# A change to a kernel

A Trainium2 kernel in Tile. Each change is traced through the code before it is run; then its result is given, and at the end why.

## The inputs

From the reference program:

~~~python
D_MODEL = 1024
BATCH = 1
SEQ = 256
DEPTH = 2
CTX_LEN = 256
GRID_W = 64
N_HEADS = 8
Q_LORA = 384
KV_LORA = 256
QK_NOPE = 64
QK_ROPE = 32
V_DIM = 64
QK_DIM = QK_NOPE + QK_ROPE
ROPE_BASE = 10000.0
Q_BLOCK = 128
F_GROUPS = 4
F_GROUP_W = 128
F_WIDTH = F_GROUPS * F_GROUP_W
RNN_WIDTH = 512
RNN_HEADS = 8
RNN_BLOCK = RNN_WIDTH // RNN_HEADS
RNN_CONV = 4
LRU_C = 8.0
D_FF = 2816
FFN_CONV = 3
N_BRANCH = 3
N_MOD = 6
EPS = 1e-6
IN_SIZES = (Q_LORA, KV_LORA, QK_ROPE, F_WIDTH, RNN_WIDTH, RNN_WIDTH, N_BRANCH * D_MODEL)
D_IN = Q_LORA + KV_LORA + QK_ROPE + F_WIDTH + 2 * RNN_WIDTH + N_BRANCH * D_MODEL
kernel_name = 'hybrid_mla_fnet_rglru_prefix_dit'
_drawn_inputs = setup_inputs
def setup_inputs(seed: int = 0) -> dict:
    key = jax.random.key(seed)
    ks = jax.random.split(key, 40)
    f32 = jnp.float32
    L, D = DEPTH, D_MODEL
    def nrm(k, shape, scale):
        return jax.random.normal(k, shape, f32) * scale
    def gain(k, shape):
        return 1.0 + 0.02 * jax.random.normal(k, shape, f32)
    u = jax.random.uniform(ks[20], (L, 2, RNN_WIDTH), f32, 0.9, 0.999)
    s = u ** (1.0 / LRU_C)
    rg_lambda = jnp.log(s) - jnp.log1p(-s)
    return {
        'x': nrm(ks[0], (BATCH, SEQ, D), 1.0),
        'c': nrm(ks[1], (BATCH, D), 1.0),
        'ctx': nrm(ks[2], (BATCH, CTX_LEN, D), 1.0),
        'c_ctx': nrm(ks[3], (D,), 1.0),
        'w_ada': nrm(ks[4], (L, D, N_MOD * D), 0.02),
        'b_ada': nrm(ks[5], (L, N_MOD * D), 0.02),
        'norm_mix': gain(ks[6], (L, D)),
        'norm_ffn': gain(ks[7], (L, D)),
        'w_in': nrm(ks[8], (L, D, D_IN), D ** -0.5),
        'q_norm': gain(ks[9], (L, Q_LORA)),
        'kv_norm': gain(ks[10], (L, KV_LORA)),
        'w_uq': nrm(ks[11], (L, Q_LORA, N_HEADS, QK_DIM), Q_LORA ** -0.5),
        'w_ukv': nrm(ks[12], (L, KV_LORA, N_HEADS, QK_NOPE + V_DIM), KV_LORA ** -0.5),
        'w_o_attn': nrm(ks[13], (L, N_HEADS * V_DIM, D), (N_HEADS * V_DIM) ** -0.5),
        'w_o_fourier': nrm(ks[14], (L, F_WIDTH, D), F_WIDTH ** -0.5),
        'rnn_conv_w': nrm(ks[15], (L, RNN_CONV, RNN_WIDTH), RNN_CONV ** -0.5),
        'rnn_conv_b': nrm(ks[16], (L, RNN_WIDTH), 0.02),
        'rg_w_a': nrm(ks[17], (L, 2, RNN_HEADS, RNN_BLOCK, RNN_BLOCK), RNN_BLOCK ** -0.5),
        'rg_b_a': nrm(ks[18], (L, 2, RNN_WIDTH), 0.02),
        'rg_w_x': nrm(ks[19], (L, 2, RNN_HEADS, RNN_BLOCK, RNN_BLOCK), RNN_BLOCK ** -0.5),
        'rg_b_x': nrm(ks[21], (L, 2, RNN_WIDTH), 0.02),
        'rg_lambda': rg_lambda,
        'w_o_rnn': nrm(ks[22], (L, RNN_WIDTH, D), RNN_WIDTH ** -0.5),
        'w_out': nrm(ks[23], (L, D, D), D ** -0.5),
        'w_up': nrm(ks[24], (L, D, 2 * D_FF), D ** -0.5),
        'ffn_conv_w': nrm(ks[25], (L, FFN_CONV, 2 * D_FF), FFN_CONV ** -0.5),
        'ffn_conv_b': nrm(ks[26], (L, 2 * D_FF), 0.02),
        'w_down': nrm(ks[27], (L, D_FF, D), D_FF ** -0.5),
        'final_norm': gain(ks[28], (D,)),
    }
def setup_inputs(seed=0):
    import zlib
    import numpy as np
    out = dict(_drawn_inputs(seed))
    spreads = {}
    factors = {'norm_mix': 3.616,
     'norm_ffn': 5.232,
     'q_norm': 8.0,
     'kv_norm': 8.0,
     'rg_b_a': 8.0,
     'rg_b_x': 8.0,
     'ffn_conv_b': 5.361,
     'final_norm': 2.696}
    for name, (base, spread) in spreads.items():
        noise = np.random.default_rng([zlib.crc32(name.encode()), seed]).standard_normal(out[name].shape)
        drawn = base * np.exp(spread * noise) if base else spread * noise
        out[name] = __import__('jax').numpy.asarray(drawn.astype(out[name].dtype))
    for name, factor in factors.items():
        out[name] = (out[name] * factor).astype(out[name].dtype)
    return out
~~~

## The kernel

This version passes the check below. Parts that the changes do not touch are left out, as marked.

~~~python
import math
from contextlib import ExitStack, contextmanager
import numpy as np
import concourse.bass as bass
import concourse.tile as tile
from concourse import mybir
from concourse.masks import make_identity
from concourse._compat import with_exitstack
F32 = mybir.dt.float32
F32R = mybir.dt.float32r
AF = mybir.ActivationFunctionType
ALU = mybir.AluOpType
AX = mybir.AxisListType
P = 128
RATE = 0.5
ATT = dict(mm=3, sc=2, pt=1, pv=1)
AHEAD = 1
POOLJ = ()
CQ = 0
KP = 1
PRE = (0, 0)
FILLS = ({12: 1}, {2: 3, 6: 3})
D = 1024
SEQ = 256
CTX = 256
T = CTX + SEQ
DEPTH = 2
HEADS = 8
QL = 384
KVL = 256
NOPE = 64
ROPE = 32
VD = 64
HALF = SEQ // 2
GRID_W = 64
FG = 4
FW = 512
RNN = 512
DFF = 2816
NF = DFF // P
EPS = 1e-6
SCALE = (NOPE + ROPE) ** -0.5
C_CQ, C_CKV, C_KR, C_UF, C_UR, C_UG, C_GL = 0, 384, 640, 672, 1184, 1696, 2208
# ... lines 44 to 47 left out
    col = (pos % GRID_W).astype(np.float32)
# ... lines 49 to 65 left out
def backbone(ctx: ExitStack, tc: tile.TileContext, a: dict, out: bass.AP):
    nc = tc.nc
    const = ctx.enter_context(tc.tile_pool(name="const", bufs=1))
    par = ctx.enter_context(tc.tile_pool(name="par", bufs=2))
    small = ctx.enter_context(tc.tile_pool(name="small", bufs=4))
    wp = ctx.enter_context(tc.tile_pool(name="wp", bufs=3))
    count = [0]
    def nm(s):
        count[0] += 1
        return f"{s}_{count[0]}"
    where = {}
    def slot(s, tag="n", dtype=F32R, w=512):
        pool, bufs = where[tag]
        return pool.tile([P, w], dtype, tag=tag, name=nm(s), bufs=bufs)
    def pair(s, tag, w=512):
        return slot(s + "h", tag, w=w), slot(s + "l", tag, w=w)
    @contextmanager
    def phase(name, **tags):
        with tc.tile_pool(name=nm(name), bufs=1, reuse_waits="tile") as pool:
            was = {t: where.get(t) for t in tags}
            where.update({t: (pool, n) for t, n in tags.items()})
            yield
            where.update(was)
    bank_of = {}
    @contextmanager
    def banks(alias={}, **tags):
        with tc.tile_pool(name=nm("banks"), bufs=1, space=bass.MemoryType.PSUM, reuse_waits="tile") as pool:
            was = dict(bank_of)
            bank_of.update({t: (pool, t, n) for t, n in tags.items()})
            bank_of.update({t: (pool, u, tags[u]) for t, u in alias.items()})
            yield
            bank_of.clear()
            bank_of.update(was)
    def bank(s, tag=None):
        pool, t, n = bank_of[tag or s]
        return pool.tile([P, 512], F32, tag=t, name=nm(s), bufs=n)
    def mm(o, lhsT, rhs, start, stop):
        nc.tensor.matmul(o, lhsT, rhs, start=start, stop=stop)
    def gemm(o, parts):
        n = len(parts)
        for i, (wh, wl, xh, xl) in enumerate(parts):
            mm(o, wh, xh, i == 0, False)
            mm(o, wh, xl, False, False)
            mm(o, wl, xh, False, i == n - 1)
    def copy(eng, out, in_):
        if eng is nc.scalar:
            nc.scalar.copy(out, in_)
        else:
            eng.tensor_copy(out, in_)
    def split(hi, lo, src, lo_eng=None, hi_eng=None):
        copy(hi_eng or nc.scalar, hi, src)
        (lo_eng or nc.vector).tensor_tensor(lo, src, hi, op=ALU.subtract)
    def chunk(src, kt, c, tag="raw"):
        t = slot("raw", tag, F32, 2048)
        v = t[:, : kt * c].rearrange("p (k c) -> p k c", c=c)
        tc.keep_in_program_order(nc.sync.dma_start(v, src))
        return v
    def chain(*gens):
        for g in gens:
            yield from g
    ticks = []
    def load(src, kt, c):
        if ticks:
            ticks[0]()
        return chunk(src.rearrange("(k p) c -> p k c", p=P), kt, c)
    wmode = {"hi": [nc.scalar], "lo": [nc.vector], "n": 0}
    def wunit(kt, c):
        return [
            wp.tile([P, 1024], F32R, tag=t, name=nm(t))[:, : kt * c].rearrange("p (k c) -> p k c", c=c) for t in ("wh", "wl")
        ]
    def wsplit(h, lo, v):
        n = wmode["n"]
        split(h, lo, v, wmode["lo"][n % len(wmode["lo"])], wmode["hi"][n % len(wmode["hi"])])
    def unit(v):
        h, lo = wunit(v.shape[1], v.shape[2])
        wsplit(h, lo, v)
        wmode["n"] += 1
        return h, lo
    def columns(w, c0, c1):
        kt = w.shape[0] // P
        for c in range(c0, c1, 256):
            n = min(256, c1 - c)
            v = load(w[:, c : c + n], kt, n)
            for j in range(0, n, P):
                yield unit(v[:, :, j : j + P])
    def run(main, side=None, every=1):
        while True:
            left = side is not None and next(side, True) is None
            for _ in range(every):
                if next(main, True) is not None and not left:
                    return
    def zip_steps(*gens):
        for g in gens:
            yield from g
    ctx.enter_context(phase("all", h=16, n=3, s=2, acc=1, raw=3))
    ctx.enter_context(banks(dict(ss="e"), e=1))
    ident = const.tile([P, P], F32, tag="ident", name="ident")
    make_identity(nc, ident)
    ones = const.tile([P, P], F32, tag="ones", name="ones")
    nc.gpsimd.memset(ones, 1.0)
    eps = const.tile([P, 1], F32, tag="eps", name="eps")
    nc.gpsimd.memset(eps, EPS)
    crow = slot("crow", "s", F32)[0:16, 0:P]
    nc.sync.dma_start(crow[0:8, :], a["c_ctx"].rearrange("(r p) -> r p", p=P))
    nc.sync.dma_start(crow[8:16, :], a["c"].rearrange("b (r p) -> (b r) p", p=P))
    pc = bank("pc", "e")
    nc.tensor.transpose(pc[:, 0:16], crow, ident[0:16, 0:16])
    cvec = const.tile([P, 8, 32], F32, tag="cvec", name="cvec")
    nc.gpsimd.memset(cvec, 0.0)
    nc.scalar.activation(cvec[:, :, 0:2], pc[:, 0:16].rearrange("p (s k) -> p k s", s=2), AF.Silu)
    xr = [const.tile([P, T], F32, tag=f"xr{j}", name=f"xr{j}") for j in range(8)]
    def load_tokens():
        toks = [chunk(a[n][0].rearrange("(k p) c -> p k c", p=P), 2, D, "first") for n in ("ctx", "x")]
        for j in range(8):
            pt = bank("pt", "lat")
            for tt in range(4):
                nc.tensor.transpose(pt[:, tt * P : (tt + 1) * P], toks[tt // 2][:, tt % 2, j * P : (j + 1) * P], ident)
            copy((nc.vector, nc.scalar)[j % 2], xr[j], pt)
    def load_tables():
        for e in range(2):
            nc.gpsimd.dma_start(rope[e], a["rope"][e])
        nc.gpsimd.dma_start(s32[0], a["sel"])
    rope = [const.tile([P, T], F32, tag=f"rope{e}", name=f"rope{e}") for e in range(2)]
    s32 = []
    sel = const.tile([64, P], F32R, tag="sel", name="sel")
    def params(l, eng, tag="raw", w=2048):
        groups = [
            ("b_ada", a["b_ada"][l].rearrange("(r p) -> r p", p=P), 48),
            ("norm_mix", a["norm_mix"][l].rearrange("(r p) -> r p", p=P), 8),
            ("norm_ffn", a["norm_ffn"][l].rearrange("(r p) -> r p", p=P), 8),
            ("q_norm", a["q_norm"][l].rearrange("(r p) -> r p", p=P), 3),
# ... lines 197 to 204 left out
        fb = a["ffn_conv_b"][l].rearrange("(r p) -> r p", p=P)
        col = columns_of[l]
        packs = [groups[:2], groups[2:], [("fw01", fw[0:88], 88)], [("fw2", fw[88:132], 44), ("fb", fb, 44)]]
        rows4_all = slot("rows", tag, F32, w)
        rows4 = rows4_all[:, 0 : 4 * P].rearrange("p (i c) -> p i c", i=4)
        s32.append(rows4_all[0:64, 4 * P : 5 * P])
        def fetch(i):
            r = 0
            for name, src, k in packs[i]:
                eng.dma_start(rows4[r : r + k, i, :], src)
                r += k
        def spread_out(i):
            n = sum(g[2] for g in packs[i])
            pp = bank("pp", "e")
            tc.keep_in_program_order(nc.tensor.transpose(pp[:, 0:n], rows4[0:n, i, :], ident[0:n, 0:n]))
            cols = par.tile([P, n], F32, tag=f"cols{i}", name=nm("cols"))
            nc.vector.tensor_copy(cols, pp[:, 0:n])
            r = 0
            for name, src, k in packs[i]:
                col[name] = cols[:, r : r + k]
                r += k
        fetch(0)
        yield
        for i in range(1, 4):
            fetch(i)
        yield
        spread_out(0)
        yield
        for i in range(1, 4):
            spread_out(i)
        col["fw"] = [col["fw01"][:, 0:44], col["fw01"][:, 44:88], col["fw2"]]
        lam = col["lam"]
        sm = lambda s: small.tile([P, 8], F32, tag="sp", name=nm(s), bufs=8)
        neg = sm("neg")
# ... lines 239 to 243 left out
        d = sm("d")
        nc.vector.tensor_scalar(d, e, 2.0, None, op0=ALU.add)
        nc.vector.reciprocal(d, d)
        w = sm("w")
# ... lines 248 to 257 left out
        nc.vector.tensor_scalar(sp, neg, 0.0, None, op0=ALU.max)
        nc.vector.scalar_tensor_tensor(sp, acc, 2.0, sp, op0=ALU.mult, op1=ALU.add)
        cpos = par.tile([P, 8], F32, tag="cpos", name=nm("cpos"))
        nc.vector.tensor_scalar(cpos, sp, 8.0, None, op0=ALU.mult)
        cneg = par.tile([P, 8], F32, tag="cneg", name=nm("cneg"))
        nc.vector.tensor_scalar(cneg, sp, -8.0, None, op0=ALU.mult)
        col["cpos"], col["cneg"] = cpos, cneg
        yield
    def ada_steps(l, blk, col, res, tag="raw"):
        pa = bank("pa", "e")
        for k in range(8):
            v = chunk(a["w_ada"][l][k * P : (k + 1) * P, blk * 2048 : (blk + 1) * 2048].unsqueeze(1), 1, 2048, tag)
            for j in range(4):
                mm(pa[32 * j : 32 * j + 32, :], cvec[:, k, :], v[:, 0, 512 * j : 512 * (j + 1)], k == 0, k == 7)
            if k < 7:
                yield
        rows = slot("adar", "s", F32)
        nc.vector.tensor_copy(rows, pa)
        pt = bank("pt", "e")
        for q in range(4):
            nc.tensor.transpose(pt[:, q * P : (q + 1) * P], rows[:, q * P : (q + 1) * P], ident)
        view = pt.rearrange("p (q j r) -> p j q r", q=4, r=32)
        bias = col["b_ada"][:, blk * 16 : (blk + 1) * 16].rearrange("p (j q) -> p j q", q=4)
        for s in range(2):
            nc.vector.tensor_tensor(
                res[:, s, :].rearrange("p (j q) -> p j q", q=4), view[:, :, :, s], bias, op=ALU.add
            )
        yield
    def ada_half(l, blk, hf, col, res, tag):
        pa = bank("pa", "lat")[:, 0:256]
        w = a["w_ada"][l][:, blk * 2048 : (blk + 1) * 2048].rearrange("(i q p) (c f) -> p i q c f", p=P, q=2, c=2)
        for i in range(4):
            t = slot("raw", tag, F32, 2048).rearrange("p (q c f) -> p q c f", q=2, c=2)
            for q in range(2):
                tc.keep_in_program_order(nc.sync.dma_start(t[:, q], w[:, i, q, :, hf * 512 : (hf + 1) * 512]))
                for g in range(4):
                    c = slice((g % 2) * 256, (g % 2 + 1) * 256)
                    mm(pa[32 * g : 32 * g + 32, :], cvec[:, 2 * i + q, :], t[:, q, g // 2, c], i + q == 0, i + q == 4)
        yield
        rows = slot("adar", "s", F32)[:, 0:256]
        nc.scalar.copy(rows, pa)
        pt = bank("pt", "e")
        for q in range(2):
            nc.tensor.transpose(pt[:, q * P : (q + 1) * P], rows[:, q * P : (q + 1) * P], ident)
        view = pt[:, 0:256].rearrange("p (q c u r) -> p r c u q", q=2, c=2, u=2)
        split_cols = lambda x: x.rearrange("p (c h u q) -> p c h u q", c=2, h=2, u=2)[:, :, hf]
        bias = split_cols(col["b_ada"][:, blk * 16 : (blk + 1) * 16])
        for s in range(2):
            nc.vector.tensor_tensor(split_cols(res[:, s, :]), view[:, s], bias, op=ALU.add)
        yield
    def spread(steps, rate):
        n = [0.0]
        def tick():
            n[0] += rate
            while n[0] >= 1.0:
                n[0] -= 1.0
                next(steps, None)
        ticks[:] = [tick]
    def emit(steps, n=1 << 30):
        for _ in range(n):
            if next(steps, True):
                return
    def gains(scale, g, fs=(slice(0, 8),), t=None):
        if t is None:
            t = par.tile([P, 2, 8], F32, tag="gain", name=nm("gain"), bufs=2)
        for f in fs:
            gb = g[:, f].unsqueeze(1).to_broadcast([P, 2, f.stop - f.start])
            nc.vector.scalar_tensor_tensor(t[:, :, f], scale[:, :, f], 1.0, gb, op0=ALU.add, op1=ALU.mult)
        return t
    class SumSquares:
        def __init__(self, count, n, apart=1):
            self.summed, self.n, self.terms = count - apart, n, []
        def add(self, i, t, eng=nc.gpsimd, r=None):
            r = r or slice(0, self.n)
            apart = i - self.summed + 1
            if i == 0 or apart <= 0 or len(self.terms) == apart:
                sq = slot("sq", "s" if i else "acc", F32)
                if i == 0 or apart > 0:
                    self.terms.append(sq)
            else:
                sq = self.terms[apart]
            nc.scalar.activation(sq[:, r], t[:, r], AF.Square)
            if i > 0 and apart <= 0:
                eng.tensor_tensor(self.terms[0][:, r], self.terms[0][:, r], sq[:, r], op=ALU.add)
        def inv_rms(self, width, r=None):
# ... lines 343 to 349 left out
            r = small.tile([P, 4], F32, tag="r", name=nm("r"))[:, 0:ntt]
# ... lines 351 to 353 left out
            return r
        def inv_rms_rows(self, width, r=None):
            r = self.inv_rms(width, r)
            ntt = r.shape[1]
            rb = bank("rb")[:, 0 : ntt * P]
            for i in range(ntt):
                mm(rb[:, i * P : (i + 1) * P], r[:, i : i + 1].to_broadcast([P, P]), ident, True, True)
            return rb
    def modulate(j, h, r, rb, gain, shift):
        s, f = r.start // CTX, slot("hf", "n", F32)
        g, b = gain[:, s, j : j + 1], shift[:, s, j : j + 1]
        nc.vector.scalar_tensor_tensor(f[:, r], xr[j][:, r], g, rb, op0=ALU.mult, op1=ALU.mult)
        nc.scalar.activation(h[0][:, r], f[:, r], AF.Identity, bias=b)
        if j in POOLJ:
            nc.scalar.activation(f[:, r], f[:, r], AF.Identity, bias=b)
            nc.gpsimd.tensor_tensor(h[1][:, r], f[:, r], h[0][:, r], op=ALU.subtract)
        else:
            nc.vector.scalar_tensor_tensor(h[1][:, r], f[:, r], b, h[0][:, r], op0=ALU.add, op1=ALU.subtract)
    def streams(t0):
        return [slice(s * CTX, (s + 1) * CTX) for s in range(t0 // CTX, 2)]
    def modulated(hs, squares, t0, scale, col, shift, norm="norm_ffn"):
        rbs = []
        def emit_stream(r):
            rbs.append((r, squares.inv_rms_rows(D, slice(r.start - t0, r.stop - t0))))
            if r.stop == T:
                gain = gains(scale, col[norm])
                hs.extend(pair("h", "h") for _ in range(8))
                for r, rb in rbs:
                    for j, h in enumerate(hs):
                        modulate(j, h, r, rb, gain, shift)
        return emit_stream
    def normed(tiles, g, width, n, tag):
        sq = SumSquares(len(tiles), n)
        for i, t in enumerate(tiles):
            sq.add(i, t[:, 0:n], nc.vector)
        rb = sq.inv_rms_rows(width)
        res = []
        for i, t in enumerate(tiles):
            f = slot("nf", "n", F32)
            nc.vector.scalar_tensor_tensor(f[:, 0:n], t[:, 0:n], g[:, i : i + 1], rb, op0=ALU.mult, op1=ALU.mult)
            hi, lo = pair("n", tag, n)
            split(hi, lo, f[:, 0:n])
            res.append((hi, lo))
        return res
    def project(u, xs, r, parts=None, tag="mm"):
        hv, lv = u
        o = bank("proj", tag)[:, 0 : r.stop - r.start]
        for q in parts or [r]:
            oq = o[:, q.start - r.start : q.stop - r.start]
            gemm(oq, [(hv[:, k, :], lv[:, k, :], xs[k][0][:, q], xs[k][1][:, q]) for k in range(len(xs))])
        return o
    ALL = slice(0, T)
    def mixer(l, col, ada_cols, last, h, tiles_of, steps, squares, first, then, open_banks):
        t0 = CTX if last else 0
        W = T - t0
        NS = W // CTX
        X, Y = slice(t0, T), slice(0, W)
        w_in = a["w_in"][l]
        def latents():
            v2 = slot("raw", "raw", F32, 2048)[:, 0:1280].rearrange("p (k c) -> p k c", c=160)
            vs = []
            for half in range(2):
                r = slice(half * 512, (half + 1) * 512)
                vs.append(load(w_in[r, 0:512], 4, 512))
                nc.sync.dma_start(
                    v2[:, 4 * half : 4 * half + 4, :], w_in[r, 512:672].rearrange("(k p) c -> p k c", p=P)
                )
                yield
            parts = ((0, 0, P, ALL), (1, P, P, ALL), (0, P, 64, ALL), (2, 0, P, X), (2, P, P, X), (1, 0, P, X))
            os, us = [], []
            def units(half):
                uh, ul = wunit(4, 192)
                v = v2[:, 4 * half : 4 * half + 4, :]
                for d0, c0, w in ((0, 0, 160), (160, 144, 16), (176, 128, 16)):
                    wsplit(uh[:, :, d0 : d0 + w], ul[:, :, d0 : d0 + w], v[:, :, c0 : c0 + w])
                us[:] = [(uh, ul), unit(vs[half][:, :, 256:512]), unit(vs[half][:, :, 0:256])]
            def partial(half, i, q=None):
                ui, c0, m, r = parts[i]
                c, q = slice(c0, c0 + m), q or r
                o = os[i][:, q.start - r.start : q.stop - r.start]
                for k in range(4):
                    (hh, hl), first, end = h[4 * half + k], half == 0 and k == 0 and q.start == r.start, half == 1 and k == 3
                    mm(o, us[ui][0][:, k, c], hh[:, q], first, False)
                    mm(o, us[ui][0][:, k, c], hl[:, q], False, False)
                    mm(o, us[ui][1][:, k, c], hh[:, q], False, end)
            def evacuated(i, tag):
                t = slot("lr", tag, F32, parts[i][3].stop - parts[i][3].start)
                copy(nc.scalar, t, os[i])
                return t
            units(0)
            yield
            os[:] = [bank("lat")[0 : p[2], 0 : p[3].stop - p[3].start] for p in parts]
            tiles_of(0)
            yield
            tiles_of(1)
            for q in streams(0) if l else [ALL]:
                for i in range(6):
                    if q.start >= parts[i][3].start:
                        partial(0, i, q)
            yield
            units(1)
            for i in range(3):
                partial(1, i)
            ckv = [evacuated(1, "pt"), evacuated(0, "pt")]
            ckvn = normed(ckv, col["kv_norm"], KVL, T, "ckvn")
            pre = [value_weights(0)]
            for i in range(3, 6):
                partial(1, i)
            pre.append(query_weights(0))
            emit(steps, PRE[l])
            kf = slot("kf", "n", F32)
            nc.vector.tensor_tensor(kf[0:64, :], os[2], rope[1][0:64, :], op=ALU.mult)
            krh, krl = pair("kr", "pr")
            split(krh[0:64, :], krl[0:64, :], kf[0:64, :])
            o = bank("krot", "rb")
            mm(o, sel, krh[0:64, :], True, False)
            mm(o, sel, krl[0:64, :], False, True)
            keys = []
            for i in range(nkeys):
                two = []
                for e in range(2):
                    hi, lo = pair("k", "key")
                    r = slice(64, 128) if e == 0 else slice(0, 64)
                    if i == 0 or not KP:
                        split(hi[r, :], lo[r, :], o[r, :])
                    else:
                        for x, y in zip((hi, lo), keys[0][e]):
                            nc.gpsimd.tensor_copy(x[r, :], y[r, :])
                    two.append((hi, lo))
                keys.append(two)
            cq = [evacuated(i, "att") for i in (3, 4, 5)]
            lats.extend((cq, ckvn, keys, pre))
            yield
        def features(U, tag, where):
            for half in range(2):
                v = load(w_in[:, C_UF + half * 256 : C_UF + (half + 1) * 256], 8, 256)
# ... lines 490 to 506 left out
        def fourier(U):
# ... lines 508 to 516 left out
            def positions(two):
                o = bank("fa", "mg")
                for z, (g, s) in enumerate(two):
                    r = slice(g * P, (g + 1) * P)
                    gemm(
                        o[:, z * SEQ : (z + 1) * SEQ],
                        [(U[2 * s + k][0][:, r], U[2 * s + k][1][:, r], *dl[k]) for k in range(2)],
                    )
                ah, al = slot("ah", "hd"), slot("al", "gw")
                split(ah, al, o)
                return ah, al
# ... lines 528 to 555 left out
            return res
        def value_weights(hf):
            v = load(a["w_ukv"][l].rearrange("d h e -> d (h e)")[:, hf * 512 : (hf + 1) * 512], 2, 512)
            u = wunit(2, 512)
            v4, h4, l4 = [w.rearrange("p k (h e) -> p k h e", e=VD) for w in (v, *u)]
            for z in range(2):
                wsplit(h4[:, :, 4 * z : 4 * z + 4, :], l4[:, :, 4 * z : 4 * z + 4, :], v4[:, :, z::2, :])
            return u
        def query_weights(p):
            v = load(a["w_uq"][l].rearrange("d h e -> d (h e)")[:, p * 192 : (p + 1) * 192], 3, 192)
            u = wunit(3, 256)
            for d0, c0, w in (
                (0, 0, 96), (96, 80, 16), (112, 64, 16),
                (128, 160, 32), (160, 176, 16), (176, 160, 16), (192, 96, 64),
            ):
                wsplit(u[0][:, :, d0 : d0 + w], u[1][:, :, d0 : d0 + w], v[:, :, c0 : c0 + w])
            return u
        def attention(att, cq, ckvn, keys, pre, fill):
            vals, heads, cqn = {}, {}, []
            def values(hf, kvh, kvl):
                vals[hf] = []
                for tt in range(4):
                    r = slice(tt * P, (tt + 1) * P)
                    o = bank("v", "mm")[:, 0:256]
                    gemm(o, [(ckvn[k][0][:, r], ckvn[k][1][:, r], kvh[:, k, 256:], kvl[:, k, 256:]) for k in range(2)])
                    if tt % 2 == 0:
                        hi, lo = pair("v", "val")
                    c = slice((tt % 2) * 256, (tt % 2 + 1) * 256)
                    split(hi[:, c], lo[:, c], o)
                    vals[hf].append((hi[:, c], lo[:, c]))
            def nopes(p, kvh, kvl):
                o = bank("kn", "mm")
                c = slice((p % 2) * P, (p % 2 + 1) * P)
                gemm(o, [(kvh[:, k, c], kvl[:, k, c], *ckvn[k]) for k in range(2)])
                kp = keys[p % nkeys]
                split(kp[0][0][0:64, :], kp[0][1][0:64, :], o[0:64, :])
                split(kp[1][0][64:128, :], kp[1][1][64:128, :], o[64:128, :])
            def queries(p, qh, ql):
                for e in range(2):
                    c = slice(e * P, (e + 1) * P)
                    o = project((qh[:, :, c], ql[:, :, c]), cqn, Y)
                    f = slot("qf", "n", F32)
                    nc.vector.tensor_tensor(f[:, Y], o, rope[e][:, X], op=ALU.mult)
                    hi, lo = pair("q", "q", W)
                    split(hi, lo, f[:, Y], nc.gpsimd)
                    heads[p, e] = (hi, lo)
            def scores(p, e, s):
# ... lines 603 to 606 left out
                for i in range(2):
# ... lines 608 to 610 left out
                    mx = small.tile([P, 1], F32, tag="mx", name=nm("mx"))
                    nc.vector.reduce_max(mx, o, axis=AX.X)
                    nmx = small.tile([P, 1], F32, tag="nmx", name=nm("nmx"))
                    nc.vector.tensor_scalar(nmx, mx, -SCALE, None, op0=ALU.mult)
                    pr = slot("pr", "pr", F32)
                    sm = small.tile([P, 1], F32, tag="sm", name=nm("sm"))
                    nc.scalar.activation(pr[:, 0:nk], o, AF.Exp, bias=nmx, scale=SCALE, accum_out=sm)
                    rs = small.tile([P, 1], F32, tag="rs", name=nm("rs"))
# ... lines 619 to 683 left out
        def recurrent(res):
            cw, cb = col["conv_w"], col["conv_b"]
            def gate_weights(j):
                wh, wl = pair("gw", "gw")
                v = par.tile([P, 4, 64], F32, tag="rg", name=nm("rg"), bufs=1)
# ... lines 689 to 761 left out
        def merge(b, br, wo, gofs):
            for mp in range(4):
# ... lines 764 to 771 left out
                for z in range(2):
# ... lines 773 to 779 left out
                    elif b == 1:
                        nc.gpsimd.tensor_tensor(M[m], M[m], g, op=ALU.add)
                    else:
                        nc.vector.tensor_tensor(M[m], M[m], g, op=ALU.add)
                        hi, lo = slot("mh", "br", w=W), slot("ml", "att", w=W)
                        split(hi, lo, M[m])
                        merged.append((hi, lo))
                yield
        nkeys = 2
        def project_out():
            held = []
            for m, u in enumerate(columns(a["w_out"][l], 0, D)):
                held.append((m, u))
                if m < 6:
                    finish(held, merged, [Y], ada_cols[1][:, :, 0:8], t0, squares)
                elif m == 7:
                    first()
                    finish(held, merged, ranges(t0), ada_cols[1][:, :, 0:8], t0, squares, None, then)
        att, rnn, lats = [], [], []
        lat = latents()
        for _ in range(3):
            next(lat)
            yield
        lat_banks = open_banks()
        for _ in range(2):
            next(lat)
            yield
        U = []
        with phase("mix", att=8, **(dict(U=4) if last else {})):
            if last:
                tags = dict(key=8, val=4, cqn=6, ckvn=4, q=6, pr=4, pt=8)
            else:
                tags = dict(key=8, val=4, cqn=6, ckvn=4, q=4, pr=4, pt=6)
            with phase("mla", **tags):
                next(lat)
                lat_banks.close()
                with banks(dict(rb="mm", ss="mm"), **ATT):
                    fill = features(U, *(("U", "mm") if last else ("M", "mg")))
                    run(attention(att, *lats, fill))
                    if last:
                        emit(fill)
            tags = dict(M=8, br=12, sg=2, gw=2, u=3, ri=4, av=2, hd=2, ug=1)
            if last:
                tags.update(br=16, gw=4, u=4, ri=7, av=3, hd=4)
            with phase("branch", **tags), banks(dict(rb="rc", out="mg"), mg=3, rc=4):
                if not last:
                    emit(fill)
                four = fourier(U)
                wmode["hi"] = [nc.vector]
                if last:
# ... lines 830 to 836 left out
    def residual(m, o, gate, t0, q):
        for r in streams(t0):
            s, y = r.start // CTX, slice(r.start - t0, r.stop - t0)
            if q.start <= y.start < q.stop:
                nc.vector.scalar_tensor_tensor(
                    xr[m][:, r], o[:, y], gate[:, s, m : m + 1], xr[m][:, r], op0=ALU.mult, op1=ALU.add
                )
    def ranges(t0):
        return [slice(r.start - t0, r.stop - t0) for r in streams(t0)]
    def finish(held, xs, qs, gate, t0, squares, also=None, then=None):
        os = [bank("out")[:, 0 : T - t0] for _ in held]
        for q in qs:
            for (m, (uh, ul)), o in zip(held, os):
                gemm(o[:, q], [(uh[:, k, :], ul[:, k, :], xs[k][0][:, q], xs[k][1][:, q]) for k in range(len(xs))])
                residual(m, o, gate, t0, q)
                squares.add(m, xr[m][:, t0:], r=q)
                if also:
                    also(m)
            if then:
                then(slice(q.start + t0, q.stop + t0))
        held.clear()
    def ahead(units, n=1):
        return chain([next(units) for _ in range(n)], units)
    def ffn(l, col, ada_cols, last, h, ups, steps, squares, first, then):
        t0 = CTX if last else 0
        W = T - t0
        X, Y = slice(t0, T), slice(0, W)
# ... lines 864 to 869 left out
        def conv(o, f, name):
            c = slot(name, "c", F32, W)
            nc.scalar.activation(c, o, AF.Identity, scale=fw[1][:, f : f + 1], bias=fb[:, f : f + 1])
            c3, o3 = [x.rearrange("p (s t) -> p s t", t=CTX) for x in (c, o)]
            nc.vector.scalar_tensor_tensor(
                c3[:, :, 1:], o3[:, :, :255], fw[0][:, f : f + 1], c3[:, :, 1:], op0=ALU.mult, op1=ALU.add
            )
            nc.vector.scalar_tensor_tensor(
                c3[:, :, :255], o3[:, :, 1:], fw[2][:, f : f + 1], c3[:, :, :255], op0=ALU.mult, op1=ALU.add
            )
            return c
# ... lines 881 to 902 left out
        with phase("ffn", gT=32, c=8), banks(dict(out="mm"), mm=5, rb=2):
            for i in range(0, NF, 2):
                rs = streams(t0) if i == 0 else None
                us = [conv(project(next(ups), h, X, rs), i + z, "up") for z in range(2)]
                for z in range(2):
# ... lines 908 to 911 left out
                    split(hi, lo, g)
                    gT.append((hi, lo))
                if i == 12:
                    down(0, 14)
            down(14, NF)
        ticks.clear()
    fn = const.tile([P, 8], F32, tag="fn", name="fn")
    ys = []
    def to_tokens(j):
        if not ys:
            ys.extend([slot("y", "h", F32) for _ in range(2)] for _ in range(2))
        f = slot("yf", "n", F32)
        nc.vector.tensor_scalar(f[:, 0:SEQ], xr[j][:, CTX:], fn[:, j : j + 1], None, op0=ALU.mult)
        pt = bank("yt", "rb")
        for i in range(2):
            nc.tensor.transpose(pt[:, i * P : (i + 1) * P], f[:, i * P : (i + 1) * P], ident)
        for i in range(2):
            c = slice((j % 4) * P, (j % 4 + 1) * P)
            copy((nc.vector, nc.scalar)[i], ys[i][j // 4][:, c], pt[:, i * P : (i + 1) * P])
    columns_of = [{} for _ in range(DEPTH)]
    adas = [[par.tile([P, 2, 16], F32, tag=f"ada{b}", name=nm("ada")) for b in range(3)] for _ in range(DEPTH)]
    ada = lambda l, b: ada_steps(l, b, columns_of[l], adas[l][b])
    def latent_banks():
        stack = ExitStack()
        stack.enter_context(banks(lat=6, rb=1))
        return stack
    lat_banks = latent_banks()
    squares = SumSquares(8, T)
    h = [pair("h", "h") for _ in range(8)]
    first_n = []
    gain = par.tile([P, 2, 8], F32, tag="gain", name=nm("gain"), bufs=2)
    def first_tiles(half):
        gains(adas[0][0][:, :, 8:16], columns_of[0]["norm_mix"], (slice(4 * half, 4 * half + 4),), gain)
        shift = adas[0][0][:, :, 0:8]
        for j in range(4 * half, 4 * half + 4):
            (hi, lo), n0, hf = h[j], first_n[j], slot("hf", "n", F32)
            for s in range(2):
                q = slice(s * CTX, (s + 1) * CTX)
                g, b = gain[:, s, j : j + 1], shift[:, s, j : j + 1]
                nc.vector.tensor_scalar(hf[:, q], n0[:, q], g, b, op0=ALU.mult, op1=ALU.add)
                nc.scalar.activation(hi[:, q], n0[:, q], AF.Identity, scale=g, bias=b)
            nc.vector.tensor_tensor(lo, hf, hi, op=ALU.subtract)
    def first_up(l):
        ups.append(ahead(columns(a["w_up"][l], 0, DFF)))
    h_ffn, sq_ffn, ups, then = [], SumSquares(8, T, 2), [], []
    mix = mixer(0, columns_of[0], adas[0], False, h, first_tiles, chain(ada(0, 1), ada(0, 2)), sq_ffn, lambda: first_up(0), lambda r: then[0](r), lambda: lat_banks)
    with phase("start", first=9, rows=1):
        par0 = params(0, nc.gpsimd, "rows", 5 * P)
        load_tokens()
        next(par0)
        load_tables()
        next(par0)
        for j in range(8):
            squares.add(j, xr[j], nc.vector)
        halves = [ada_half(0, 0, hf, columns_of[0], adas[0][0], "first") for hf in range(2)]
        next(halves[0])
        next(mix)
        next(halves[1])
        next(mix)
        rb = squares.inv_rms_rows(D)
        for j in range(8):
            if j % 4 == 0:
                four = slot("n0", "first", F32, 2048)
            n0 = four[:, (j % 4) * T : (j % 4 + 1) * T]
            nc.vector.tensor_tensor(n0, xr[j], rb, op=ALU.mult)
            first_n.append(n0)
        next(par0)
        next(mix)
        emit(halves[0])
        next(mix)
        emit(halves[1])
        tc.keep_in_program_order(nc.vector.tensor_copy(sel, s32[0]))
        next(mix)
        emit(par0)
    then.append(modulated(h_ffn, sq_ffn, 0, adas[0][2][:, :, 0:8], columns_of[0], adas[0][1][:, :, 8:16]))
    emit(mix)
    def final_gains():
        rows = slot("fr", "s", F32)[0:8, 0:P]
        nc.gpsimd.dma_start(rows, a["final_norm"].rearrange("(r p) -> r p", p=P))
        yield
        pf = bank("pf", "e")
        tc.keep_in_program_order(nc.tensor.transpose(pf[:, 0:8], rows, ident[0:8, 0:8]))
        nc.vector.tensor_copy(fn, pf[:, 0:8])
        yield
    steps = chain(iter([None] * 3), params(1, nc.gpsimd), final_gains(), ada(1, 0))
    h_mix, sq_mix, cs = [], SumSquares(8, T, 2), adas[1]
    to_mix = modulated(h_mix, sq_mix, 0, cs[0][:, :, 8:16], columns_of[1], cs[0][:, :, 0:8], "norm_mix")
    steps_mix = chain(ada(1, 1), ada(1, 2))
    h_ffn1, sq_ffn, ups1 = [], SumSquares(8, T - CTX, 2), []
    to_ffn = modulated(h_ffn1, sq_ffn, CTX, cs[2][:, :, 0:8], columns_of[1], cs[1][:, :, 8:16])
    mix = mixer(
        1, columns_of[1], adas[1], True, h_mix, lambda half: None, steps_mix, sq_ffn,
        lambda: ups1.append(ahead(columns(a["w_up"][1], 0, DFF))), to_ffn, latent_banks,
    )
    ffn(0, columns_of[0], adas[0], False, h_ffn, ups, steps, sq_mix, lambda: [next(mix) for _ in range(3)], to_mix)
    emit(mix)
    squares = SumSquares(8, T - CTX, 2)
    ffn(1, columns_of[1], adas[1], True, h_ffn1, ups1, None, squares, None, None)
    r = squares.inv_rms(D)
    for z in range(2):
        for i in range(2):
# ... lines 1013 to 1017 left out
_INS = [
# ... lines 1019 to 1022 left out
def kernel(**inputs):
# ... lines 1024 to 1029 left out
    for n, v in data.items():
        arrays[f"in_{n}_dram"] = v
        aps[n] = nc.dram_tensor(f"in_{n}_dram", v.shape, mybir.dt.from_np(v.dtype), kind="ExternalInput").ap()
    out = nc.dram_tensor("out_0_dram", (1, SEQ, D), F32, kind="ExternalOutput").ap()
# ... lines 1034 to 1038 left out
~~~

## The check

Each version is built for the chip and then run in the instruction-level simulator with its race detector on. The run must end, and the outputs must be finite and agree with the reference within bounds. A version can fail by a data race, a semaphore race, a deadlock, NaN or inf, wrong values, a read of memory that it has not written, or a refusal by the build. The simulator fills memory that was never written with NaN and refuses most reads of bytes that still belong to an earlier tile. Tile gives a tile its slot at its first write; tiles of one tag take their slots in the order in which the code first writes them, while other ready work may be reordered; a deadlock over slots is found when the kernel is built.

## Change 1, to the kernel above

~~~diff
--- before.py
+++ after.py
@@ -15,6 +15,7 @@
 RATE = 0.5
 ATT = dict(mm=3, sc=2, pt=1, pv=1)
 AHEAD = 1
+FJ = (1, 3, 5)
 POOLJ = ()
 CQ = 0
 KP = 1
@@ -174,8 +175,16 @@
     nc.gpsimd.memset(cvec, 0.0)
     nc.scalar.activation(cvec[:, :, 0:2], pc[:, 0:16].rearrange("p (s k) -> p k s", s=2), AF.Silu)
     xr = [const.tile([P, T], F32, tag=f"xr{j}", name=f"xr{j}") for j in range(8)]
+    sums = small.tile([P, 2, 4], F32, tag="sums", name="sums", bufs=1)
     def load_tokens():
         toks = [chunk(a[n][0].rearrange("(k p) c -> p k c", p=P), 2, D, "first") for n in ("ctx", "x")]
+        for tt in range(4):
+            for z in range(2):
+                junk = slot("sq", "s", F32)
+                nc.scalar.activation(
+                    junk, toks[tt // 2][:, tt % 2, z * 512 : (z + 1) * 512], AF.Square,
+                    accum_out=sums[:, z, tt : tt + 1],
+                )
         for j in range(8):
             pt = bank("pt", "lat")
             for tt in range(4):
@@ -283,24 +292,23 @@
                 res[:, s, :].rearrange("p (j q) -> p j q", q=4), view[:, :, :, s], bias, op=ALU.add
             )
         yield
-    def ada_half(l, blk, hf, col, res, tag):
-        pa = bank("pa", "lat")[:, 0:256]
-        w = a["w_ada"][l][:, blk * 2048 : (blk + 1) * 2048].rearrange("(i q p) (c f) -> p i q c f", p=P, q=2, c=2)
-        for i in range(4):
-            t = slot("raw", tag, F32, 2048).rearrange("p (q c f) -> p q c f", q=2, c=2)
-            for q in range(2):
-                tc.keep_in_program_order(nc.sync.dma_start(t[:, q], w[:, i, q, :, hf * 512 : (hf + 1) * 512]))
+    def ada_quarter(l, blk, part, col, res, tag):
+        o = bank("pa", ("e", "rb")[part % 2])
+        pa, pt = o[:, 0:P], o[:, P : 2 * P]
+        w = a["w_ada"][l][:, blk * 2048 : (blk + 1) * 2048].rearrange("(i q p) (c f) -> p i q c f", p=P, q=4, c=2)
+        for i in range(2):
+            t = slot("raw", tag, F32, 2048).rearrange("p (q c f) -> p q c f", q=4, c=2)
+            for q in range(4):
+                tc.keep_in_program_order(nc.sync.dma_start(t[:, q], w[:, i, q, :, part * 256 : (part + 1) * 256]))
                 for g in range(4):
-                    c = slice((g % 2) * 256, (g % 2 + 1) * 256)
-                    mm(pa[32 * g : 32 * g + 32, :], cvec[:, 2 * i + q, :], t[:, q, g // 2, c], i + q == 0, i + q == 4)
+                    c = slice((g % 2) * P, (g % 2 + 1) * P)
+                    mm(pa[32 * g : 32 * g + 32, :], cvec[:, 4 * i + q, :], t[:, q, g // 2, c], i + q == 0, i + q == 4)
         yield
-        rows = slot("adar", "s", F32)[:, 0:256]
+        rows = slot("adar", "s", F32)[:, 0:P]
         nc.scalar.copy(rows, pa)
-        pt = bank("pt", "e")
-        for q in range(2):
-            nc.tensor.transpose(pt[:, q * P : (q + 1) * P], rows[:, q * P : (q + 1) * P], ident)
-        view = pt[:, 0:256].rearrange("p (q c u r) -> p r c u q", q=2, c=2, u=2)
-        split_cols = lambda x: x.rearrange("p (c h u q) -> p c h u q", c=2, h=2, u=2)[:, :, hf]
+        nc.tensor.transpose(pt, rows, ident)
+        view = pt.rearrange("p (c u r) -> p r c u", c=2, u=2)
+        split_cols = lambda x: x.rearrange("p (c h u) -> p c h u", c=2, u=2)[:, :, part]
         bias = split_cols(col["b_ada"][:, blk * 16 : (blk + 1) * 16])
         for s in range(2):
             nc.vector.tensor_tensor(split_cols(res[:, s, :]), view[:, s], bias, op=ALU.add)
@@ -410,55 +418,95 @@
         X, Y = slice(t0, T), slice(0, W)
         w_in = a["w_in"][l]
         def latents():
-            v2 = slot("raw", "raw", F32, 2048)[:, 0:1280].rearrange("p (k c) -> p k c", c=160)
-            vs = []
-            for half in range(2):
-                r = slice(half * 512, (half + 1) * 512)
-                vs.append(load(w_in[r, 0:512], 4, 512))
-                nc.sync.dma_start(
-                    v2[:, 4 * half : 4 * half + 4, :], w_in[r, 512:672].rearrange("(k p) c -> p k c", p=P)
-                )
-                yield
-            parts = ((0, 0, P, ALL), (1, P, P, ALL), (0, P, 64, ALL), (2, 0, P, X), (2, P, P, X), (1, 0, P, X))
+            parts = ((P, ALL), (P, ALL), (64, ALL), (P, X), (P, X), (P, X))
             os, us = [], []
-            def units(half):
-                uh, ul = wunit(4, 192)
-                v = v2[:, 4 * half : 4 * half + 4, :]
-                for d0, c0, w in ((0, 0, 160), (160, 144, 16), (176, 128, 16)):
-                    wsplit(uh[:, :, d0 : d0 + w], ul[:, :, d0 : d0 + w], v[:, :, c0 : c0 + w])
-                us[:] = [(uh, ul), unit(vs[half][:, :, 256:512]), unit(vs[half][:, :, 0:256])]
-            def partial(half, i, q=None):
-                ui, c0, m, r = parts[i]
-                c, q = slice(c0, c0 + m), q or r
+            kn = 4 if l else 2
+            loaded = []
+            def load_rows(step):
+                r = slice(step * kn * P, (step + 1) * kn * P)
+                if l:
+                    if step == 0:
+                        loaded.append(slot("raw", "raw", F32, 2048)[:, 0:1280].rearrange("p (k c) -> p k c", c=160))
+                    loaded.append(load(w_in[r, 0:512], kn, 512))
+                    nc.sync.dma_start(
+                        loaded[0][:, 4 * step : 4 * step + 4, :], w_in[r, 512:672].rearrange("(k p) c -> p k c", p=P)
+                    )
+                else:
+                    loaded.append(load(w_in[r, 0:672], kn, 672))
+            def units(step):
+                if l:
+                    u = wunit(kn, 192)
+                    v = loaded[0][:, 4 * step : 4 * step + 4, :]
+                    pieces = [(u, ((0, 0, 160), (160, 144, 16), (176, 128, 16)), v)]
+                    pieces += [(wunit(kn, 256), ((0, c, 256),), loaded[1 + step]) for c in (256, 0)]
+                    where = ((0, 0), (1, P), (0, P), (2, 0), (2, P), (1, 0))
+                else:
+                    v = loaded[step]
+                    pieces = [
+                        (wunit(kn, 448), ((0, 512, 160), (160, 656, 16), (176, 640, 16), (192, 256, 256)), v),
+                        (wunit(kn, 256), ((0, 0, 256),), v),
+                    ]
+                    where = ((0, 0), (0, 320), (0, P), (1, 0), (1, P), (0, 192))
+                for u, cs, v in pieces:
+                    for d0, c0, w in cs:
+                        wsplit(u[0][:, :, d0 : d0 + w], u[1][:, :, d0 : d0 + w], v[:, :, c0 : c0 + w])
+                us[:] = [
+                    [x[:, :, c0 : c0 + m] for x in pieces[z][0]] for (z, c0), (m, r) in zip(where, parts)
+                ]
+            def partial(step, i, q=None):
+                r = parts[i][1]
+                q = q or r
                 o = os[i][:, q.start - r.start : q.stop - r.start]
-                for k in range(4):
-                    (hh, hl), first, end = h[4 * half + k], half == 0 and k == 0 and q.start == r.start, half == 1 and k == 3
-                    mm(o, us[ui][0][:, k, c], hh[:, q], first, False)
-                    mm(o, us[ui][0][:, k, c], hl[:, q], False, False)
-                    mm(o, us[ui][1][:, k, c], hh[:, q], False, end)
+                for k in range(kn):
+                    kk = step * kn + k
+                    hh, hl = h[kk]
+                    mm(o, us[i][0][:, k], hh[:, q], kk == 0 and q.start == r.start, False)
+                    mm(o, us[i][0][:, k], hl[:, q], False, False)
+                    mm(o, us[i][1][:, k], hh[:, q], False, kk == 7)
             def evacuated(i, tag):
-                t = slot("lr", tag, F32, parts[i][3].stop - parts[i][3].start)
+                r = parts[i][1]
+                t = slot("lr", tag, F32, r.stop - r.start)
                 copy(nc.scalar, t, os[i])
                 return t
-            units(0)
-            yield
-            os[:] = [bank("lat")[0 : p[2], 0 : p[3].stop - p[3].start] for p in parts]
-            tiles_of(0)
-            yield
-            tiles_of(1)
-            for q in streams(0) if l else [ALL]:
-                for i in range(6):
-                    if q.start >= parts[i][3].start:
-                        partial(0, i, q)
-            yield
-            units(1)
+            def open_sums():
+                os[:] = [bank("lat")[0:m, 0 : r.stop - r.start] for m, r in parts]
+            if l:
+                for step in range(2):
+                    load_rows(step)
+                    yield
+                units(0)
+                yield
+                open_sums()
+                yield
+                for q in streams(0):
+                    for i in range(6):
+                        if q.start >= parts[i][1].start:
+                            partial(0, i, q)
+                yield
+            else:
+                load_rows(0)
+                yield
+                for step in range(3):
+                    load_rows(step + 1)
+                    yield
+                    units(step)
+                    if step == 0:
+                        open_sums()
+                    tiles_of(step)
+                    for i in range(6):
+                        partial(step, i)
+                    yield
+                tiles_of(3)
+                yield
+            end = 8 // kn - 1
+            units(end)
             for i in range(3):
-                partial(1, i)
+                partial(end, i)
             ckv = [evacuated(1, "pt"), evacuated(0, "pt")]
             ckvn = normed(ckv, col["kv_norm"], KVL, T, "ckvn")
             pre = [value_weights(0)]
             for i in range(3, 6):
-                partial(1, i)
+                partial(end, i)
             pre.append(query_weights(0))
             emit(steps, PRE[l])
             kf = slot("kf", "n", F32)
@@ -797,11 +845,11 @@
                     finish(held, merged, ranges(t0), ada_cols[1][:, :, 0:8], t0, squares, None, then)
         att, rnn, lats = [], [], []
         lat = latents()
-        for _ in range(3):
+        for _ in range(3 if l else 0):
             next(lat)
             yield
         lat_banks = open_banks()
-        for _ in range(2):
+        for _ in range(2 if l else 8):
             next(lat)
             yield
         U = []
@@ -936,52 +984,55 @@
         stack.enter_context(banks(lat=6, rb=1))
         return stack
     lat_banks = latent_banks()
-    squares = SumSquares(8, T)
     h = [pair("h", "h") for _ in range(8)]
     first_n = []
     gain = par.tile([P, 2, 8], F32, tag="gain", name=nm("gain"), bufs=2)
-    def first_tiles(half):
-        gains(adas[0][0][:, :, 8:16], columns_of[0]["norm_mix"], (slice(4 * half, 4 * half + 4),), gain)
+    def first_tiles(part):
+        gains(adas[0][0][:, :, 8:16], columns_of[0]["norm_mix"], (slice(2 * part, 2 * part + 2),), gain)
         shift = adas[0][0][:, :, 0:8]
-        for j in range(4 * half, 4 * half + 4):
+        for j in range(2 * part, 2 * part + 2):
             (hi, lo), n0, hf = h[j], first_n[j], slot("hf", "n", F32)
             for s in range(2):
                 q = slice(s * CTX, (s + 1) * CTX)
                 g, b = gain[:, s, j : j + 1], shift[:, s, j : j + 1]
                 nc.vector.tensor_scalar(hf[:, q], n0[:, q], g, b, op0=ALU.mult, op1=ALU.add)
                 nc.scalar.activation(hi[:, q], n0[:, q], AF.Identity, scale=g, bias=b)
-            nc.vector.tensor_tensor(lo, hf, hi, op=ALU.subtract)
+            (nc.gpsimd if j in FJ else nc.vector).tensor_tensor(lo, hf, hi, op=ALU.subtract)
     def first_up(l):
         ups.append(ahead(columns(a["w_up"][l], 0, DFF)))
     h_ffn, sq_ffn, ups, then = [], SumSquares(8, T, 2), [], []
     mix = mixer(0, columns_of[0], adas[0], False, h, first_tiles, chain(ada(0, 1), ada(0, 2)), sq_ffn, lambda: first_up(0), lambda r: then[0](r), lambda: lat_banks)
-    with phase("start", first=9, rows=1):
+    with phase("start", first=7, n0=2, rows=1):
         par0 = params(0, nc.gpsimd, "rows", 5 * P)
         load_tokens()
         next(par0)
         load_tables()
         next(par0)
-        for j in range(8):
-            squares.add(j, xr[j], nc.vector)
-        halves = [ada_half(0, 0, hf, columns_of[0], adas[0][0], "first") for hf in range(2)]
-        next(halves[0])
+        r = small.tile([P, 4], F32, tag="r", name=nm("r"))
+        nc.vector.tensor_tensor(r, sums[:, 0, :], sums[:, 1, :], op=ALU.add)
+        nc.scalar.activation(r, r, AF.Sqrt, bias=eps, scale=1.0 / D)
+        nc.vector.reciprocal(r, r)
+        quarters = [ada_quarter(0, 0, part, columns_of[0], adas[0][0], "first") for part in range(4)]
         next(mix)
-        next(halves[1])
-        next(mix)
-        rb = squares.inv_rms_rows(D)
+        rb = bank("rb")
+        for i in range(4):
+            mm(rb[:, i * P : (i + 1) * P], r[:, i : i + 1].to_broadcast([P, P]), ident, True, True)
         for j in range(8):
             if j % 4 == 0:
-                four = slot("n0", "first", F32, 2048)
+                four = slot("n0", "n0", F32, 2048)
             n0 = four[:, (j % 4) * T : (j % 4 + 1) * T]
             nc.vector.tensor_tensor(n0, xr[j], rb, op=ALU.mult)
             first_n.append(n0)
+        next(quarters[0])
         next(par0)
+        for part in range(3):
+            next(mix)
+            next(quarters[part + 1])
+            emit(quarters[part])
+            next(mix)
+        emit(quarters[3])
         next(mix)
-        emit(halves[0])
-        next(mix)
-        emit(halves[1])
         tc.keep_in_program_order(nc.vector.tensor_copy(sel, s32[0]))
-        next(mix)
         emit(par0)
     then.append(modulated(h_ffn, sq_ffn, 0, adas[0][2][:, :, 0:8], columns_of[0], adas[0][1][:, :, 8:16]))
     emit(mix)
~~~

### Trace

1. The diff, hunk by hunk.
 - `FJ = (1, 3, 5)`: constant choosing an engine.
 - `sums`, [P,2,4] in `small`; `load_tokens` adds eight Square activations, junk in tag `s`, accumulator into `sums`.
 - `ada_half` becomes `ada_quarter`: one bank `o`, tag `e` for even parts and `rb` for odd; `pa` is columns 0:128 and `pt` 128:256; two `first` slots per quarter.
 - `latents`: layer 0 runs four row steps of two k-tiles; layer 1 keeps two halves.
 - `mixer`: advance counts 3/2 for layer 1 and 0/8 for layer 0.
 - `first_tiles(part)` handles two tiles; `lo` on GpSimd for `FJ`.
 - Start phase: `first=7, n0=2`; the norm is taken from `sums`; new order of `quarters`, `par0`, `mix`.

2. Are all bytes of `sums` written before being read? The loops tt 0..3 and z 0..1 write `sums[:, z, tt : tt + 1]`, all eight columns. Token tt*128+p sits at `toks[tt // 2][:, tt % 2]`, and two 512 halves cover 1024 features. `r` adds both halves, takes the root at scale 1/D with `eps`, and inverts. The matmul of broadcast `r[:, i]` against `ident` gives r[n] in every row, for token i*128+n. The values hold. The junk tiles rotate through two `s` slots, each with a single writer and no later reader, so they drain.

3. Is the quarter's arithmetic right? Rows are (i q p) with i 0..1, q 0..3, so `cvec[:, 4 * i + q]` is k = 0..7. Start comes at i+q = 0 only; stop at i+q = 4 only for (1,3), the last. Group g writes partitions 32g..32g+31 with c = g//2, u = g%2. After the transpose, column 32g+r is viewed as (c u r), and the result index is c*8 + part*2 + u, for example part 3, c=1, u=1 gives 15. These agree with `(c h u)` for h = 4. `pt` in the same bank as `pa` is written only after `rows` has been copied out, because the transpose reads `rows`; its flag clear touches a finished sum.

4. Do the latents cover the right columns for layer 0? Unit 0 has 448 columns: 0:160 from 512, two swapped 16s, 192:448 from 256. Part 1 at 320 is column 384:512, part 5 at 192 is 256:384, part 0 is 512:640, part 2 is the rotary 64. Size is 2*448 = 896 of 1024. `kk` runs 0..7 over the four steps, with start at 0 and stop at 7. Yields are 1+6+1 = 8, which matches the eight advances; layer 1 gives 2+1+1+1 = 5, matching 3+2. Layer 0 advances the mixer once, six times in the loop, then once more: eight, so the phase exits with step 3's tiles made.

5. Who holds bank `e` in the start phase? It has one buffer: `banks(dict(ss="e"), e=1)`. The order in the code is now:
 - `next(quarters[0])`: `o = bank("pa", ("e", "rb")[part % 2])` with part 0 takes `e`; 32 matmuls write `pa`, then it yields.
 - `next(par0)`, the third advance. The first did `fetch(0)`, the second `fetch(i)` for 1..3, so this one does `spread_out(0)`: `pp = bank("pp", "e")` and a transpose writing `pp`.
 - Only later, in the loop's first trip, `emit(quarters[0])` copies `pa` out, transposes into `pt`, and adds the bias.
 Some lines of `params` are left out, but the old code needed `col["b_ada"]` at `emit(halves[0])`, after the same third advance, so the third advance must contain `spread_out(0)`.

6. Can `pp` get its slot? First writes of tag `e` follow the code: `o` of quarter 0, then `pp`. With one slot, `pp` must await the release of `o`, and that release depends on every access to `o`. These include the final `nc.vector.tensor_tensor(split_cols(res[:, s, :]), view[:, s], bias, op=ALU.add)`, where `view` is in `o`.

7. Does that last access need `pp`? `bias = split_cols(col["b_ada"][...])`. `b_ada` is in `packs[0]` (`groups[:2]`), and `col[name] = cols[:, r : r + k]`, where `cols` is written by `nc.vector.tensor_copy(cols, pp[:, 0:n])`. So: `pp`'s transpose waits for the release of `o`; the release waits for the bias add; the bias add waits for `cols`; `cols` waits for `pp`. The cycle closes inside one slot.

8. Could reordering break it? The scheduler may move ready work, but the bias add is never ready without `cols`, and first writes of one tag keep code order; `pp`'s transpose is further held by `tc.keep_in_program_order`. Could `pp` reside elsewhere? `latent_banks` adds only `lat` and `rb`; `e` still names the single outer bank. In the removed code, `pa` lay in `lat` and `pt` took `e` only after `spread_out(0)`, which is the ordering this change lost.

9. Remaining places, briefly. `rb` is used by the norm rows, then quarters 1 and 3; its readers all precede `next(quarters[1])` in the code, and quarter 1 is emitted before quarter 3 opens. `first` plus `n0` is 7+2 = 9 slots of 8 KiB, as earlier. GpSimd in `first_tiles` reads and writes SBUF only. The `e` use of quarter 2 comes after quarter 0's emit. None of these adds a fault.

10. Weighing: the cycle over bank `e` is certain on every schedule and is met while the kernel is built, ahead of any run. The forecast is a deadlock over slots between quarter 0's accumulator and the first parameter transpose.

Verdict before the run: it deadlocks (chance of passing: 3 in 100).

### Result

The version deadlocked.

~~~text
DeadlockException: Deadlock detected!
Tile pp_57_281 (needed by I-282, InstMatmult from kernel.py::228) is waiting for a slot of tag 'e' of pool 'banks_2' (bufs=1); all of that tag's slots are held by pa_54_238.
Tile wh_83_456 (needed by I-466, InstTensorCopy from kernel.py::113) is waiting for a slot of tag 'wh' of pool 'wp' (bufs=3); all of that tag's slots are held by wh_64_335, wh_66_337, wh_81_454.
Tile pa_88_519 (needed by I-522, InstMatmult from kernel.py::104) is waiting for a slot of tag 'rb' of pool 'banks_11' (bufs=1); all of that tag's slots are held by pa_60_287.
Tile rg_627_2684 (needed by I-2685, InstDMACopy from kernel.py::739) is waiting for a slot of tag 'rg' of pool 'par' (bufs=1); all of that tag's slots are held by rg_605_2575.
If the tiles on a line above must be live at the same time, raise bufs= for their tag or give some of them another tag.
  line 1085, in kernel: with tile.TileContext(nc) as tc:
~~~

## Trying a fix

Steps 5 to 7 found it: `pp_57_281` wants the only `e` slot, which `pa_54_238`, quarter 0's bank, holds. The `wh` and `rb` lines follow from quarter 0 never ending; the `rg` line is likely downstream too. With both tiles in the one-slot tag `e`, `spread_out(0)` must precede quarter 0's first write.

~~~diff
--- before.py
+++ after.py
@@ -1024,6 +1024,6 @@
             nc.vector.tensor_tensor(n0, xr[j], rb, op=ALU.mult)
             first_n.append(n0)
+        next(par0)
         next(quarters[0])
-        next(par0)
         for part in range(3):
             next(mix)
~~~

With the swap, `pp` is written and copied to `cols` before quarter 0 claims `e`, so the bias add can finish. Quarter 2 follows quarter 0's end, and the later `pp` tiles follow quarter 2. On `rb`, quarter 1 ends before quarter 3 opens. No tile or bank is added. The remaining risk is a fault that the failed build hid, in the `wh` rotation or the left-out lines; it seems small. Chance of passing: 88 in 100.

The patched version passed the check.

The run confirms the swap: with `next(par0)` first, the deadlock is gone and no hidden fault shows; the patched version was not run on a chip. The patch cures the fault by reordering two calls, and keeps the whole change. Quarter 0's matmuls into `e` now wait until `pp` has been copied to `cols`. That the `rg` line was downstream was a guess at left-out lines, marked as likely.

## Why change 1 failed

The rule comes from the code's `e=1` and from Tile's giving a slot at first write, in code order within a tag: a slot stays held until its tile's last access, so no later tile of a single-buffer tag may supply what that access needs. The earlier kernel was protected because `ada_half` put `pa` in `lat` and took `e` for `pt` only after `spread_out(0)`.

On a chip. The build stops while the instructions are being ordered, so no program exists and nothing reaches a chip.

The trace in hindsight. Steps 5 to 8 decided it: the slot of `e`, the bias add's need of `cols`, and the fixed order of first writes. The failing build shows that reordering did not break the cycle, and the patched version passed with the two calls swapped, which agrees with step 9's finding no further fault.

To carry over. When a change moves a tile into a single-buffer tag, list every other tile of that tag whose first write stands in the code between the moved tile's first write and its last access, and check whether any access of the moved tile depends, directly or through other tiles, on one of them.
